# Closing layer norm of the last pass: work moved between Vector, Scalar and GpSimd, with a half-by-half join and Vector statistics for the last unit

A Trainium2 kernel in raw Bass, reviewed for correctness before it was run.

## The reference

~~~python
import math
import jax, jax.numpy as jnp
from jax import lax
import numpy as np
D_MODEL = 1024
BATCH = 1
SEQ = 256
DEPTH = 1
DEC_BATCH = 1
DEC_SEQ = 2048
PAST_LEN = 128
N_ATTN_HEADS = 4
QK_DIM = 64
V_DIM = 2 * QK_DIM
ATTN_WIDTH = N_ATTN_HEADS * V_DIM
QK_WIDTH = N_ATTN_HEADS * 2 * QK_DIM
N_FOURIER_GROUPS = 4
FOURIER_GROUP_DIM = 128
FOURIER_WIDTH = N_FOURIER_GROUPS * FOURIER_GROUP_DIM
MIX_WIDTH = ATTN_WIDTH + FOURIER_WIDTH
IN_WIDTH = 2 * QK_WIDTH + ATTN_WIDTH + FOURIER_WIDTH
D_FF = -(-8 * D_MODEL // (3 * 256)) * 256
ROPE_THETA = 10000.0
Q_BLOCK = 128
LN_EPS = 1e-5
ALPHA = (2 * DEPTH) ** 0.25
BETA = (8 * DEPTH) ** -0.25
N_MOD = 6
kernel_name = 'hymba_fnet_diffattn_deepnorm_encoder'
def _layer_norm(x):
    xf = x.astype(jnp.float32)
    mu = xf.mean(-1, keepdims=True)
    var = jnp.square(xf - mu).mean(-1, keepdims=True)
    return ((xf - mu) * lax.rsqrt(var + LN_EPS)).astype(x.dtype)
def _rms_norm(x):
    xf = x.astype(jnp.float32)
    return (xf * lax.rsqrt(jnp.mean(xf * xf, -1, keepdims=True) + LN_EPS)).astype(x.dtype)
def _rope_tables(seq):
    inv = ROPE_THETA ** (-jnp.arange(0, QK_DIM, 2, dtype=jnp.float32) / QK_DIM)
    ang = jnp.arange(seq, dtype=jnp.float32)[:, None] * inv[None, :]
    return jnp.cos(ang), jnp.sin(ang)
def _apply_rope(x, cos, sin):
    c = cos[None, :, None, None, :]
    s = sin[None, :, None, None, :]
    x1, x2 = jnp.split(x.astype(jnp.float32), 2, axis=-1)
    return jnp.concatenate([x1 * c - x2 * s, x2 * c + x1 * s], axis=-1).astype(x.dtype)
def _diff_attention(q, k, v, lam):
    b, s = q.shape[0], q.shape[1]
    nb = s // Q_BLOCK
    scale = QK_DIM ** -0.5
    qb = q.reshape(b, nb, Q_BLOCK, N_ATTN_HEADS, 2, QK_DIM).transpose(1, 0, 2, 3, 4, 5)
    def block(qi):
        sc = jnp.einsum('bqhcd,bkhcd->bhcqk', qi, k, preferred_element_type=jnp.float32) * scale
        p = jax.nn.softmax(sc, axis=-1)
        w = p[:, :, 0] - lam * p[:, :, 1]
        return jnp.einsum('bhqk,bkhd->bqhd', w.astype(v.dtype), v)
    o = lax.map(block, qb)
    return o.transpose(1, 0, 2, 3, 4).reshape(b, s, N_ATTN_HEADS, V_DIM)
def _fourier_mix(u, w_f):
    b, s, _ = u.shape
    ug = u.reshape(b, s, N_FOURIER_GROUPS, FOURIER_GROUP_DIM).astype(jnp.float32)
    f = jnp.fft.fft2(ug, axes=(1, 3), norm='ortho').real.astype(u.dtype)
    return jnp.einsum('bsgc,gcd->bsgd', f, w_f).reshape(b, s, FOURIER_WIDTH)
def _layer(x, c, l, w_ada, b_ada, w_in, lambda_q1, lambda_k1, lambda_q2, lambda_k2, subln_g,
           w_fourier, w_out, ln1_g, ln1_b, w_gate, w_up, w_down, ln2_g, ln2_b):
    b, s, _ = x.shape
    lambda_init = 0.8 - 0.6 * math.exp(-0.3 * l)
    mod = jnp.einsum('bd,de->be', jax.nn.silu(c), w_ada[l]) + b_ada[l]
    sh1, sc1, g1, sh2, sc2, g2 = jnp.split(mod[:, None, :], N_MOD, axis=-1)
    h = _layer_norm(x) * (1 + sc1) + sh1
    proj = jnp.einsum('bsd,de->bse', h, w_in[l])
    q, k, v, u = jnp.split(proj, [QK_WIDTH, 2 * QK_WIDTH, 2 * QK_WIDTH + ATTN_WIDTH], axis=-1)
    cos, sin = _rope_tables(s)
    q = _apply_rope(q.reshape(b, s, N_ATTN_HEADS, 2, QK_DIM), cos, sin)
    k = _apply_rope(k.reshape(b, s, N_ATTN_HEADS, 2, QK_DIM), cos, sin)
    v = v.reshape(b, s, N_ATTN_HEADS, V_DIM)
    lam = (jnp.exp(jnp.sum(lambda_q1[l].astype(jnp.float32) * lambda_k1[l].astype(jnp.float32)))
           - jnp.exp(jnp.sum(lambda_q2[l].astype(jnp.float32) * lambda_k2[l].astype(jnp.float32)))
           + lambda_init)
    o = _diff_attention(q, k, v, lam)
    o = _rms_norm(o) * subln_g[l] * (1 - lambda_init)
    f = _fourier_mix(u, w_fourier[l])
    mixed = jnp.concatenate([o.reshape(b, s, ATTN_WIDTH), f], axis=-1)
    mix_out = jnp.einsum('bse,ed->bsd', mixed, w_out[l])
    x = _layer_norm(ALPHA * x + (1 + g1) * mix_out) * ln1_g[l] + ln1_b[l]
    h = _layer_norm(x) * (1 + sc2) + sh2
    a = jax.nn.silu(jnp.einsum('bsd,df->bsf', h, w_gate[l])) * jnp.einsum('bsd,df->bsf', h, w_up[l])
    ffn = jnp.einsum('bsf,fd->bsd', a, w_down[l])
    x = _layer_norm(ALPHA * x + (1 + g2) * ffn) * ln2_g[l] + ln2_b[l]
    return x
def setup_inputs(seed: int = 0) -> dict:
    key = jax.random.key(seed)
    ks = jax.random.split(key, 24)
    nrm = lambda k, shape, s: jax.random.normal(k, shape, jnp.float32) * s
    w_in = nrm(ks[4], (DEPTH, D_MODEL, IN_WIDTH), D_MODEL ** -0.5)
    v_scale = jnp.concatenate([jnp.ones((2 * QK_WIDTH,), jnp.float32),
                               jnp.full((ATTN_WIDTH,), BETA, jnp.float32),
                               jnp.ones((FOURIER_WIDTH,), jnp.float32)])
    w_in = w_in * v_scale
    return {
        'x_prompt': nrm(ks[0], (BATCH, SEQ, D_MODEL), 1.0),
        'x_sample': nrm(ks[1], (DEC_BATCH, DEC_SEQ, D_MODEL), 1.0),
        'c_prompt': nrm(ks[2], (BATCH, D_MODEL), 1.0),
        'c_sample': nrm(ks[3], (DEC_BATCH, D_MODEL), 1.0),
        'w_ada': nrm(ks[5], (DEPTH, D_MODEL, N_MOD * D_MODEL), 0.1 * D_MODEL ** -0.5),
        'b_ada': nrm(ks[6], (DEPTH, N_MOD * D_MODEL), 0.01),
        'w_in': w_in,
        'lambda_q1': nrm(ks[7], (DEPTH, QK_DIM), 0.1),
        'lambda_k1': nrm(ks[8], (DEPTH, QK_DIM), 0.1),
        'lambda_q2': nrm(ks[9], (DEPTH, QK_DIM), 0.1),
        'lambda_k2': nrm(ks[10], (DEPTH, QK_DIM), 0.1),
        'subln_g': 1.0 + nrm(ks[11], (DEPTH, V_DIM), 0.02),
        'w_fourier': nrm(ks[12], (DEPTH, N_FOURIER_GROUPS, FOURIER_GROUP_DIM, FOURIER_GROUP_DIM), FOURIER_GROUP_DIM ** -0.5),
        'w_out': nrm(ks[13], (DEPTH, MIX_WIDTH, D_MODEL), BETA * MIX_WIDTH ** -0.5),
        'ln1_g': 1.0 + nrm(ks[14], (DEPTH, D_MODEL), 0.02),
        'ln1_b': nrm(ks[15], (DEPTH, D_MODEL), 0.02),
        'w_gate': nrm(ks[16], (DEPTH, D_MODEL, D_FF), BETA * D_MODEL ** -0.5),
        'w_up': nrm(ks[17], (DEPTH, D_MODEL, D_FF), BETA * D_MODEL ** -0.5),
        'w_down': nrm(ks[18], (DEPTH, D_FF, D_MODEL), BETA * D_FF ** -0.5),
        'ln2_g': 1.0 + nrm(ks[19], (DEPTH, D_MODEL), 0.02),
        'ln2_b': nrm(ks[20], (DEPTH, D_MODEL), 0.02),
    }
def reference(x_prompt, x_sample, c_prompt, c_sample, w_ada, b_ada, w_in, lambda_q1, lambda_k1,
              lambda_q2, lambda_k2, subln_g, w_fourier, w_out, ln1_g, ln1_b, w_gate, w_up, w_down,
              ln2_g, ln2_b):
    y_prompt = x_prompt
    y_sample = x_sample
    for l in range(DEPTH):
        y_prompt = _layer(y_prompt, c_prompt, l, w_ada, b_ada, w_in, lambda_q1, lambda_k1, lambda_q2,
                          lambda_k2, subln_g, w_fourier, w_out, ln1_g, ln1_b, w_gate, w_up, w_down,
                          ln2_g, ln2_b)
        y_sample = _layer(y_sample, c_sample, l, w_ada, b_ada, w_in, lambda_q1, lambda_k1, lambda_q2,
                          lambda_k2, subln_g, w_fourier, w_out, ln1_g, ln1_b, w_gate, w_up, w_down,
                          ln2_g, ln2_b)
    return (y_prompt, y_sample)
_drawn_inputs = setup_inputs
def setup_inputs(seed=0):
    import zlib
    import numpy as np
    out = dict(_drawn_inputs(seed))
    spreads = {}
    factors = {'lambda_q1': 31.712,
     'lambda_k1': 49.64,
     'lambda_q2': 24.467,
     'lambda_k2': 38.392,
     'subln_g': 61.69,
     'ln1_g': 23.651,
     'ln1_b': 23.459,
     'ln2_g': 23.545,
     'ln2_b': 24.214,
     'w_gate': 4.852,
     'w_up': 4.733,
     'w_down': 4.731}
    for name, (base, spread) in spreads.items():
        noise = np.random.default_rng([zlib.crc32(name.encode()), seed]).standard_normal(out[name].shape)
        drawn = base * np.exp(spread * noise) if base else spread * noise
        out[name] = __import__('jax').numpy.asarray(drawn.astype(out[name].dtype))
    for name, factor in factors.items():
        out[name] = (out[name] * factor).astype(out[name].dtype)
    return out
~~~

## The kernel before

This version passed the check below.

Parts that the change does not touch are left out, as marked.

~~~python
from contextlib import ExitStack
import math
import concourse.bass as bass
from concourse import mybir
F32 = mybir.dt.float32
F32R = mybir.dt.float32r
ALU = mybir.AluOpType
ACT = mybir.ActivationFunctionType
AX_X = mybir.AxisListType.X
P = 128
D = 1024
KD = D // P
PROMPT, SAMPLE = 256, 2048
PT, ST = PROMPT // P, SAMPLE // P
NT = PT + ST
HEADS, QK, MAPS = 4, 64, 2
GROUPS = 4
WIDTH = 2048
MOD = 6 * D
FF = 2816
FT = FF // P
EPS = 1e-5
F32_MAX = 3.4028234663852886e38
ALPHA = 2 ** 0.25
LAMBDA_INIT = 0.8 - 0.6
BLOCK_TILES = 6
SH1, SC1, G1, SH2, SC2, G2 = range(6)
class Scope:
# ... lines 29 to 32 left out
    def sb(self, name, shape, dt=F32):
        return self.ctx.enter_context(self.nc.sbuf_tensor(f"{self.tag}_{name}", shape, dt))
    def ps(self, name, shape, dt=F32):
        return self.ctx.enter_context(self.nc.psum_tensor(f"{self.tag}_{name}", shape, dt))
    def sem(self, name):
        self.sems.append(self.nc.alloc_semaphore(f"{self.tag}_{name}"))
# ... lines 39 to 67 left out
LATER = (SH2 * D, SC2 * D, G1 * D, G2 * D)
def project(nc, keep, x, cT, w_ada, b_ada, lam_in, mod_rows, w_in, w_hi, rope, qs_d, ks_d, v_d, up_d, fold_d, b0_d, mid_d, q_landed, k_first, stored):
    with ExitStack() as ctx:
        s = Scope(nc, ctx, "proj")
        NCH = 4
# ... lines 73 to 98 left out
        RING = len(wa)
# ... lines 100 to 118 left out
        PIECES = 4 * KD
# ... lines 120 to 128 left out
        HALVES = 4 * len(LATER)
        SPLIT_AHEAD, NARROW = 18, 12
        ORDER = list(range(PT, NT)) + list(range(PT))
# ... lines 132 to 141 left out
        def _(sp):
# ... lines 143 to 199 left out
            for i in range(KD):
                if i >= RING:
                    sp.wait_ge(ada_w_used, i - RING + 1)
                for half in range(2):
                    part = (SH1, SC1)[half] * D
                    sp.dma_start(wa[i % RING][:, half, :], w_ada[i * P:(i + 1) * P, part:part + D]).then_inc(ada_w_landed[i % RING], 16)
                if i == 1:
                    for r in range(2):
# ... lines 208 to 297 left out
        def _(pool):
            def rstd(t):
                pool.wait_ge(var_done, t + 1)
                nc.gpsimd.tensor_tensor(mv[:, t % 2, 3:4], mv[:, t % 2, 2:3], keep["minus_half"][:], ALU.pow).then_inc(rstd_done, 1)
            def split_l(t):
                pool.wait_ge(hhi_done, t + 1)
# ... lines 304 to 436 left out
        def _(dve):
            half = QK // 2
            def norm(t):
# ... lines 440 to 445 left out
                dve.drain()
                nc.vector.tensor_scalar(mv[:, slot, 2:3], mv[:, slot, 1:2], EPS, None, ALU.add).then_inc(var_done, 1)
                dve.wait_ge(rstd_done, t + 1)
                nc.vector.tensor_scalar(x_in[:, slot, :], x_in[:, slot, :], mv[:, slot, 0:1], mv[:, slot, 3:4],
                                        ALU.subtract, ALU.mult).then_inc(xn_done, 1)
# ... lines 451 to 538 left out
            dve.drain()
            nc.vector.tensor_scalar(lam_s[:, 5:6], lam_s[:, 4:5], -LAMBDA_INIT, None, ALU.add).then_inc(lam_diff, 1)
            norm(0)
            for n in range(3):
# ... lines 543 to 589 left out
SAMPLE_STEPS = HEADS * ST
STEPS = SAMPLE_STEPS + PT
QUADS = SAMPLE_STEPS // 4 + PT
LAST_STEP = STEPS + 9
# ... lines 594 to 613 left out
def ring_order():
    place = {}
    for N in range(LAST_STEP):
        C = N - 2
# ... lines 618 to 638 left out
def attention(nc, keep, w_hi, q_landed, k_first, left, qs_d, ks_d, v_d, att_d, ahead, up_d, tab_p, w_f, chan):
    with ExitStack() as ctx:
        s = Scope(nc, ctx, "att")
        SC = QK ** -0.5
        HALF = ST // 2 * P
# ... lines 644 to 769 left out
        def _(pe):
# ... lines 771 to 811 left out
            def sum_values(m, chunk):
                if chunk == 0:
                    N = last_of(m)
# ... lines 815 to 834 left out
            for N in range(LAST_STEP):
                C = N - 2
# ... lines 837 to 851 left out
        def _(act):
# ... lines 853 to 883 left out
            for N in range(LAST_STEP):
                C = N - 2
                for g in range(4):
# ... lines 887 to 891 left out
                    for m in quads_with(turned_in, N) if g == 1 else ():
                        take(("y", m))
                        if m >= 2:
                            act.wait_ge(zs_done, m - 1)
                        nc.scalar.activation(y[:, m % 2, :, :], ring[:], ACT.Copy, scale=keep["lam_scale"][:, 0:1]).then_inc(ring_read, 1)
                    for m in quads_with(lambda m: turned_in(m) + 2, N) if g == 3 else ():
                        take(("z", m))
                        if m >= 2:
                            act.wait_ge(*split_of(m - 2))
                        nc.scalar.activation(f_raw[:, m % 2, :], ring[:], ACT.Copy, scale=keep["subln_g"][:, 0:1]).then_inc(ring_read, 1)
                    E, mp, h = (N, 0, g - 2) if g >= 2 else (N - 1, 1, g)
                    if live(E) and h < halves_of(E):
# ... lines 904 to 907 left out
        def _(pool):
            pool.wait_ge(ready, 1)
            def bounds(m):
                pool.wait_ge(ratio_done, last_of(m) + 1)
                if m >= 4:
                    pool.wait_ge(var_done, m - 3)
                pool.drain()
                nc.gpsimd.tensor_tensor(scaled[:], total[:, m % 2, 0, :], keep["lam_scale"][:].to_broadcast([P, 4]), ALU.mult)
# ... lines 916 to 920 left out
            def squares(m):
                pool.wait_ge(ring_read, place["y", m] + 1)
                if m:
                    pool.wait_ge(var_done, m)
                nc.gpsimd.tensor_tensor(y2[:], y[:, m % 2], y[:, m % 2], ALU.mult).then_inc(y2_done, 1)
            def rescale(m):
                slot = m % 2
                pool.wait_ge(var_done, m + 1)
                nc.gpsimd.tensor_tensor(rstd[:, slot], var[:, slot], halves[:], ALU.pow)
                pool.drain()
# ... lines 931 to 956 left out
        def _(dve):
# ... lines 958 to 968 left out
            def negate(N, mp):
                dve.drain()
                at_n = peak[:, N % 2, mp]
                if is_prompt(N):
                    nc.vector.tensor_scalar(at_n[:, 4:8], at_n[:, 0:4], -SC, None, ALU.mult).then_inc(peak_done, 1)
                else:
                    nc.vector.tensor_scalar(at_n[:, 4:5], at_n[:, 0:1], at_n[:, 1:2], -SC, ALU.max, ALU.mult).then_inc(peak_done, 1)
            def ratios(B):
# ... lines 977 to 993 left out
                dve.drain()
            def weigh(B, half):
                if is_prompt(B):
                    parts = [(slice(i * PROMPT, (i + 1) * PROMPT), i) for i in (2 * half, 2 * half + 1)]
                else:
                    parts = [(slice(half * HALF, (half + 1) * HALF), 0)]
                for cols, i in parts:
                    m = nc.vector.scalar_tensor_tensor(e0[:, B % 3, cols], e1[:, B % 2, cols], ratio[:, B % 2, i:i + 1],
                                                       e0[:, B % 3, cols], ALU.mult, ALU.add)
                m.then_inc((w_done, w2_done)[half], 1)
            def variance(m):
                slot = m % 2
                if is_late(m):
# ... lines 1007 to 1018 left out
                dve.drain()
                nc.vector.tensor_scalar(var[:, slot], var[:, slot], 1e-30, None, ALU.max).then_inc(var_done, 1)
            def split_out(m):
                dve.wait_ge(ring_read, place["z", m] + 1)
# ... lines 1023 to 1051 left out
FFN_ORDER = list(range(PT, NT)) + list(range(PT))
OPERANDS = 7
H_B11, H_T2, H_T3, H_B21, H_T4, H_T1, H_B22 = range(OPERANDS)
CHUNKS = PT + 4 * 4
PROMPT_SET = -1
# ... lines 1057 to 1062 left out
def fourier_to_end(nc, keep, ahead, x, fold_d, b0_d, mid_d, up_d, tab_p, tab_s, signs, att_d, w_out, mod_rows, ln1_g, ln1_b, x1_d, h7_d,
                   a_d, dn7_d, out_d, w_gu, w_dn, ln2_g, ln2_b, y):
    with ExitStack() as ctx:
        s = Scope(nc, ctx, "tail")
        W = GROUPS * P
# ... lines 1068 to 1131 left out
        BLOCKS, TILES, PARTS = NT // BLOCK_TILES, BLOCK_TILES, FT // 2
        PAIRS = TILES // 2
        HALF = PAIRS * P
        CHUNKS7 = OPERANDS * PAIRS
        RINGS = (14, 8, 8)
        PHASES = 2 * PARTS * BLOCKS
        A_ORDER = ((0, 0), (1, 0), (1, 1), (0, 1))
# ... lines 1139 to 1150 left out
        FIRST_DOWN = OPERANDS * PHASES
        PASS_PAIRS = (4, 3, 4)
        FIRST_PAIR = (0, 4, 7)
        QUEUE = NT // 2
        UNITS = 3 * QUEUE
        STAGE = 7
        W_AT = ((14336, 15360, 16384), (23552, 24576, 25600), (18432, 19456, 26624), (28672, 7168, 8192),
                (29696, 30720, 31744), (33792, 34816, 11264), (12288, 13312, 21504))
        A_AT = (10240, 17408, 27648, 9216, 32768, 20480, 22528)
        W_FREE = ((0, 0, 0, 2), (0, 0, 0, 4), (2, 2, 1, 6), (2, 3, 3, 7), (4, 4, 4, 3), (5, 5, 6, 5), (7, 7, 7, 7))
        A_FREE = (0, 1, 2, 3, 5, 6, 7)
        PIECES = [(c, p, t) for c, ts in ((0, (0, 1, 2, 3)), (1, (0, 1, 2)), (2, (3,)), (2, (0, 1, 2))) for p in range(OPERANDS) for t in ts]
        stage = cut_plain(13824, 512, "i", i=STAGE)
        a_in = [plain[:, at + i * 512:at + (i + 1) * 512] for at in (0, 4096) for i in range(4)] + [ahead[:, i, :] for i in range(4)]
        SLOTS = len(a_in)
        SUM_PLACE = ((1, 1), (0, 1), (1, 0))
        outs = [cut_plain(at, 512, "c d", c=2, d=2) for at in (2048, 10240, 15360)]
        back = [cut_plain(at, D, "c", c=2) for at in (6144, 8192)]
        gate2 = plain[:, 12288:12288 + D]
        norm_g, norm_b = (plain[:, 13312 + i * D:13312 + (i + 1) * D] for i in range(2))
        mv = s.sb("mv", [P, 4, 7])
        raw_landed, io_landed, alt_landed = s.sem("raw_landed"), s.sem("io_landed"), s.sem("alt_landed")
        wsum_done = s.sem("wsum_done")
        whi_done, wlo_done = s.sem("whi_done"), s.sem("wlo_done")
        h_landed = [s.sem(f"h_landed{i}") for i in range(14)]
        hhi_done, hlo_pool, hlo_dve = s.sem("hhi_done"), s.sem("hlo_pool"), s.sem("hlo_dve")
        prod_done, x_done, silu_done = s.sem("prod_done"), s.sem("x_done"), s.sem("silu_done")
        part_taken = s.sem("part_taken")
        mult_done = s.sem("mult_done")
        a_stored = [s.sem("a_stored0"), s.sem("a_stored1")]
        dnt_landed, t_done, t_stored = s.sem("dnt_landed"), s.sem("t_done"), s.sem("t_stored")
        stage_landed = [s.sem(f"stage_landed{i}") for i in range(STAGE)]
        w2hi_done, w2lo_pool, w2lo_dve = s.sem("w2hi_done"), s.sem("w2lo_pool"), s.sem("w2lo_dve")
        asum_done, s_stored = s.sem("asum_done"), s.sem("s_stored")
        a2_landed = [s.sem(f"a2_landed{i}") for i in range(SLOTS)]
        a2hi_done, a2lo_done = s.sem("a2hi_done"), s.sem("a2lo_done")
        down_done, first_done, taken = s.sem("down_done"), s.sem("first_done"), s.sem("taken")
        back_landed = [s.sem("back_landed0"), s.sem("back_landed1")]
        out_stored = [s.sem(f"out_stored{i}") for i in range(3)]
        row2_landed, gate2_landed = s.sem("row2_landed"), s.sem("gate2_landed")
        joined, var_done, rstd_done, normed = s.sem("final_done"), s.sem("var_done"), s.sem("rstd_done"), s.sem("normed")
        scaled, y_done = s.sem("scaled"), s.sem("y_done")
        block = ctx.enter_context(nc.Block())
        def parts(step, first=0):
            for G in range(first, BLOCKS * PARTS):
                step(G // PARTS, G % PARTS, G)
        def place_of(F):
            return "io" if F == 2 else "alt" if F > 2 and F % 2 == 0 else "raw"
        def raw_rows(F, i):
            return {"io": io[:, i, :], "alt": alt[:, i, :], "raw": raw[:, i, :, :].rearrange("p h c -> p (h c)")}[place_of(F)]
        def raw_block(F, i, h):
            return raw_rows(F, i)[:, h * 512:(h + 1) * 512]
        def raw_ready(F):
            sem = {"io": io_landed, "alt": alt_landed, "raw": raw_landed}[place_of(F)]
            return sem, 32 * sum(place_of(f) == place_of(F) for f in range(F + 1))
        def sums_of(F):
            return (both, less) if F else (io[:, 0, :512], io[:, 0, 512:])
# ... lines 1208 to 1214 left out
        END = PARTS * BLOCKS - 1
# ... lines 1216 to 1276 left out
        def out_bank(n):
            return bank[:, ring_place(FIRST_DOWN + n), :]
        def out_place(u):
            return (u - 2 * QUEUE) % 3 if u >= 2 * QUEUE else u % 2
        def stored_by(u):
            n = u - 2 * QUEUE
            done = 16 * (u // 2 + 1) if n < 0 else 16 * QUEUE * (n % 3 < 2) + 32 * (n // 3 + 1)
            return out_stored[out_place(u)], done
        def back_ready(u):
            return back_landed[u % 2], 16 * sum(2 if v < QUEUE else 1 for v in range(u % 2, u + 1, 2))
        def gate2_ready(u):
            return gate2_landed, 16 * (2 * pass_of(u) + 1 + (u % QUEUE == QUEUE - 1))
        def pieces_read():
            return [piece_low(len(PIECES) - 1), piece_low(len(PIECES) - 2)]
        def tile_number(u, c):
            return 2 * (u - 2 * QUEUE) + 1 - c
        def out_row(u, c):
            return outs[out_place(u)][:, c].rearrange("p d z -> p (d z)")
        def low_half(b, j, q):
# ... lines 1296 to 1318 left out
        def _(sp):
# ... lines 1320 to 1459 left out
            def store_out(u):
                c, q = divmod(u, QUEUE)
                sp.wait_ge(joined, 2 * (u + 1))
                sp.dma_start(out_d[c, q], outs[out_place(u)][:].rearrange("p c d z -> p (c d z)")).then_inc(stored_by(u)[0], 16)
            def load_back(u):
                c, q = divmod(u, QUEUE)
# ... lines 1466 to 1471 left out
                elif u < 2 * QUEUE + 2:
                    sp.wait_ge(joined, 2 * (u - 1))
                else:
                    sp.wait_ge(var_done, 2 * (u - 2 * QUEUE - 1))
                if c:
                    sp.wait_ge(*stored_by(u - QUEUE))
                    sp.dma_start(back[u % 2][:].rearrange("p c z -> p (c z)"), out_d[c - 1, q]).then_inc(back_landed[u % 2], 16)
                else:
                    for i in range(2):
                        sp.dma_start(back[u % 2][:, i, :], x1_d[FFN_ORDER[2 * q + i]]).then_inc(back_landed[u % 2], 16)
            def load_gate2(u):
                if u:
                    sp.wait_ge(joined, 2 * u)
                row = int(u % QUEUE != QUEUE - 1)
                sp.dma_start(gate2, mod_rows[row:row + 1, G2 * D:(G2 + 1) * D].to_broadcast([P, D])).then_inc(gate2_landed, 16)
            def rows_of_the_norm():
                for done in pieces_read():
                    sp.wait_ge(*done)
                sp.dma_start(norm_g, ln2_g.to_broadcast([P, D])).then_inc(row2_landed, 16)
                sp.dma_start(norm_b, ln2_b.to_broadcast([P, D])).then_inc(row2_landed, 16)
            def finish(u):
                for c in (1, 0):
                    sp.wait_ge(y_done, tile_number(u, c) + 1)
                    sp.dma_start(y[FFN_ORDER[2 * (u - 2 * QUEUE) + c]], out_row(u, c)).then_inc(stored_by(u)[0], 16)
            load_chunk(1)
            sp.dma_start(b0_raw, b0_d).then_inc(small_landed, 16)
# ... lines 1498 to 1605 left out
            for i in range(3):
                sp.wait_ge(*stored_by(UNITS - 1 - i))
        @block.scalar
        def _(act):
# ... lines 1610 to 1667 left out
            def normalise1(t):
                act.wait_ge(rstd2_done, t + 1)
                nc.scalar.activation(x1_n[:], x1[:, t % 2, :], ACT.Identity, bias=mv1[:, 1, t % 2, 5:6],
                                     scale=mv1[:, 1, t % 2, 3:4]).then_inc(n2_done, 1)
            def split_w(F, j):
                if j == 0:
# ... lines 1674 to 1725 left out
            def first_of_unit(u):
# ... lines 1727 to 1734 left out
                else:
                    act.wait_ge(*stored_by(u - 3))
                nc.scalar.activation(outs[out_place(u)][:, 0, 0, :], out_bank(OPERANDS * u), ACT.Copy).then_inc(first_done, 1)
            def moments(u, c):
                n = tile_number(u, c)
                tile, at, unused = out_row(u, c), mv[:, n % 4, :], back[u % 2][:, c, :]
                act.wait_ge(joined, 2 * (2 * QUEUE) + n + 1)
                nc.scalar.activation(unused, tile, ACT.Copy, accum_out=at[:, 0:1])
                act.drain()
                nc.scalar.activation(at[:, 4:5], at[:, 0:1], ACT.Copy, scale=-1.0 / D)
                act.drain()
                nc.scalar.activation(unused, tile, ACT.Square, bias=at[:, 4:5], accum_out=at[:, 1:2]).then_inc(var_done, 1)
            def normalise(u, c):
                n = tile_number(u, c)
                tile, at = out_row(u, c), mv[:, n % 4, :]
                act.wait_ge(rstd_done, n // 2 + 1)
                nc.scalar.activation(tile, tile, ACT.Identity, bias=at[:, 5:6], scale=at[:, 3:4]).then_inc(normed, 1)
            for i in range(CHUNKS):
                split_chunk(i)
                if i == 0:
                    act.wait_ge(chan_done, 1)
                    for tr in range(2):
                        nc.scalar.activation(chan_hi[:, tr, :], bank[:, 4 + tr, :], ACT.Copy).then_inc(chi_done, 1)
                if i == 1:
                    act.wait_ge(small_landed, 16 * 3)
                    nc.scalar.activation(across, across_raw, ACT.Copy).then_inc(signs_done, 1)
                    nc.scalar.activation(b0_hi, b0_raw, ACT.Copy).then_inc(b0hi_done, 1)
                    act.wait_ge(mid_summed, 1)
                    nc.scalar.activation(mid_hi[:], bank[:, 6, 0:2 * GROUPS].rearrange("p (g c) -> p g c", c=2), ACT.Copy).then_inc(midhi_done, 1)
                for part in (PROMPT_SET, 0, 1, 2):
                    if i == last_chunk(part) + 2:
# ... lines 1766 to 1797 left out
            def step(b, part, G):
                F = 2 * G
# ... lines 1800 to 1833 left out
                    split_h(b + 1, 1)
            parts(step)
            for u in range(UNITS):
                c = pass_of(u)
                for j in range(OPERANDS):
                    if j == 0:
                        first_of_unit(u)
                    if u + 1 < UNITS:
                        split_a2(u + 1, j)
                    if c < 2 and u % QUEUE == QUEUE - 1:
                        for m in pieces_of(c + 1, j, (0, 1, 2)):
                            split_piece(m)
                    if u == QUEUE + 1 + j:
                        split_piece(piece_at(2, j, 3))
                    if u > 2 * QUEUE:
                        if j in (1, 2):
                            moments(u - 1, 2 - j)
                        if j in (4, 5):
                            normalise(u - 1, 5 - j)
            for c in (1, 0):
                moments(UNITS - 1, c)
            for c in (1, 0):
                normalise(UNITS - 1, c)
        @block.gpsimd
        def _(pool):
            def split_table(i):
                pool.wait_ge(tabhi_done, i + 1)
                nc.gpsimd.tensor_tensor(tab_lo[:, i % 2, :], tab_raw[i % 3], tab_hi[:, i % 2, :].bitcast(F32),
                                        ALU.subtract).then_inc(tablo_done, 1)
            def split_wo(k):
                pool.wait_ge(wo_hi_done, k + 1)
                nc.gpsimd.tensor_tensor(wo_lo[:, k, :], wo_raw[:, k % 2, :], wo_hi[:, k, :].bitcast(F32),
                                        ALU.subtract).then_inc(wo_lo_done, 1)
            def split_m(t):
                pool.wait_ge(mhi_done, t + 1)
                nc.gpsimd.tensor_tensor(m_lo[:, t % 2, HEADS:, :], f_of(t), m_hi[:, t % 2, HEADS:, :].bitcast(F32),
                                        ALU.subtract).then_inc(mlo_done, 1)
            def rstd1(t):
                pool.wait_ge(var1_done, t + 1)
                nc.gpsimd.tensor_tensor(mv1[:, 0, t % 2, 3:4], mv1[:, 0, t % 2, 2:3], keep["minus_half"][:],
                                        ALU.pow).then_inc(rstd1_done, 1)
            def rstd2(t):
                pool.wait_ge(var2_done, t + 1)
                nc.gpsimd.tensor_scalar(mv1[:, 1, t % 2, 2:3], mv1[:, 1, t % 2, 1:2], 1.0 / D, EPS, ALU.mult, ALU.add)
                pool.drain()
                nc.gpsimd.tensor_tensor(mv1[:, 1, t % 2, 3:4], mv1[:, 1, t % 2, 2:3], keep["minus_half"][:], ALU.pow)
                pool.drain()
                nc.gpsimd.tensor_tensor(mv1[:, 1, t % 2, 5:6], mv1[:, 1, t % 2, 4:5], mv1[:, 1, t % 2, 3:4],
# ... lines 1882 to 1896 left out
            def split_h(b, j):
                for q in range(PAIRS):
                    if q in on_vector(b, j):
                        continue
                    r = chunk_of(b, j, q)
                    pool.wait_ge(hhi_done, r + 1)
                    src = h_in(b, PAIRS * j + q).rearrange("p (k t) -> p k t", t=P)
                    cols = slice(q * P, (q + 1) * P)
                    nc.gpsimd.tensor_tensor(h_lo(b, j)[:, :, cols], src, h_hi(b, j)[:, :, cols].bitcast(F32), ALU.subtract).then_inc(hlo_pool, 1)
            def split_piece(m):
                c, p, t = PIECES[m]
                pool.wait_ge(w2hi_done, m + 1)
                hi, lo = w2(p, t)
                nc.gpsimd.tensor_tensor(lo, stage[:, m % STAGE, :], hi.bitcast(F32), ALU.subtract).then_inc(w2lo_pool, 1)
            def split_a2(u, p):
                pool.wait_ge(a2hi_done, OPERANDS * u + p + 1)
                hi, lo = a2(p, u)
                nc.gpsimd.tensor_tensor(lo, a2_raw(p, u), hi.bitcast(F32), ALU.subtract).then_inc(a2lo_done, 1)
            def rstd(u):
                n = tile_number(u, 1)
                at = mv[:, n % 4:n % 4 + 2, :]
                pool.wait_ge(var_done, n + 2)
                nc.gpsimd.tensor_scalar(at[:, :, 2], at[:, :, 1], 1.0 / D, EPS, ALU.mult, ALU.add)
                pool.drain()
                nc.gpsimd.tensor_tensor(at[:, :, 3], at[:, :, 2], at[:, :, 6], ALU.pow)
                pool.drain()
                nc.gpsimd.tensor_tensor(at[:, :, 5], at[:, :, 4], at[:, :, 3], ALU.mult).then_inc(rstd_done, 1)
            def scale(u, c):
                pool.wait_ge(normed, tile_number(u, c) + 1)
                pool.wait_ge(row2_landed, 32)
                tile = out_row(u, c)
                nc.gpsimd.tensor_tensor(tile, tile, norm_g, ALU.mult).then_inc(scaled, 1)
            nc.gpsimd.memset(mv[:, :, 6], -0.5)
            for i in range(CHUNKS):
                split_table(i)
                if i % 2 and 0 <= i // 2 - 1 < KD:
                    split_wo(i // 2 - 1)
            split_m(0)
            split_m(1)
            for t in range(NT - 1):
                if 2 <= t + 1 < NT:
                    split_m(t + 1)
                for j in {14: (0, 1, 2, 3), 15: (4, 5, 6)}.get(t, ()):
                    split_w(0, j)
                if t == NT - 2:
                    split_h(0, 0)
                rstd1(t)
# ... lines 1944 to 1952 left out
            def step(b, part, G):
                F = 2 * G
# ... lines 1955 to 1968 left out
                    if G == 0 and j == 4:
                        rstd2(NT - 1)
                if opens_next(b, part):
                    split_h(b + 1, 0)
                    split_h(b + 1, 1)
            parts(step)
            for u in range(UNITS):
                c = pass_of(u)
                for j in range(OPERANDS):
                    if u + 1 < UNITS:
                        split_a2(u + 1, j)
                    if c < 2 and u % QUEUE == QUEUE - 1:
                        split_piece(piece_at(c + 1, j, 2))
                    if u == QUEUE + 1 + j:
                        split_piece(piece_at(2, j, 3))
                    if u > 2 * QUEUE + 1 and j == 0:
                        scale(u - 2, 0)
                    if u > 2 * QUEUE and j == 3:
                        rstd(u - 1)
                    if u > 2 * QUEUE and j == 6:
                        scale(u - 1, 1)
            scale(UNITS - 2, 0)
            rstd(UNITS - 1)
        @block.tensor
        def _(pe):
            def sums(i):
                part, k = chunk_place(i)
                base = first_bank(part)
                if k == 0:
                    if part == 0:
                        pe.wait_ge(clo_done, 2)
                    if part == 1:
                        pe.wait_ge(fp_done, GROUPS)
                    if part == 2:
                        pe.wait_ge(direct_done, GROUPS)
                    if part == 3:
                        pe.wait_ge(combined, 1)
                pe.wait_ge(tablo_done, i + 1)
                pe.wait_ge(oplo_done, i + 1)
                for g in range(GROUPS):
                    if part == 0 and k == 0 and g >= 2:
                        pe.wait_ge((midlo_done, mid_out)[g - 2], 1)
                    rows = slice(g * P, (g + 1) * P)
                    dst = bank[:, base + g, :]
                    stop = k == (PT - 1 if part == PROMPT_SET else 3)
# ... lines 2014 to 2023 left out
            def channels(dst, tr, g, hi, lo, start, stop):
                rows = slice(g * P, (g + 1) * P)
                nc.tensor.matmul(dst, chan_hi[:, tr, rows], hi, start=start, stop=False)
                nc.tensor.matmul(dst, chan_hi[:, tr, rows], lo, start=False, stop=False)
                return nc.tensor.matmul(dst, chan_lo[:, tr, rows], hi, start=False, stop=stop)
            def mix_channels(part):
                for g in range(GROUPS):
                    pe.wait_ge(slo_done, GROUPS * (part + 1) + g + 1)
                    if part == PROMPT_SET:
                        for tr in range(2):
                            cols = slice(tr * PROMPT, (tr + 1) * PROMPT)
                            m = channels(bank[:, first_bank(part) + g, 0:PROMPT], tr, g, sum_hi[:, g, cols], sum_lo[:, g, cols],
                                         tr == 0, tr == 1)
# ... lines 2037 to 2044 left out
            def mix_middle():
# ... lines 2046 to 2049 left out
                m.then_inc(mid_mixed, 1)
            def products(t, half):
                slot = t % 2
                if half == 0:
                    pe.wait_ge(m_landed[slot], 32 * (t // 2 + 1))
                    if t < 2:
# ... lines 2056 to 2058 left out
                else:
                    pe.wait_ge(mlo_done, t + 1)
                for k in range(4 * half, 4 * half + 4):
                    if t == 0:
                        pe.wait_ge(wo_lo_done, k + 1)
                    for c in range(2):
                        cols = slice(c * 512, (c + 1) * 512)
                        dst = acc[:, slot, c, :]
                        nc.tensor.matmul(dst, m_hi[:, slot, k, :], wo_hi[:, k, cols], start=(k == 0), stop=False)
# ... lines 2068 to 2152 left out
        def _(dve):
# ... lines 2154 to 2190 left out
            def variance1(slot, src):
# ... lines 2192 to 2195 left out
                dve.drain()
                nc.vector.tensor_scalar(mv1[:, 0, slot, 2:3], mv1[:, 0, slot, 1:2], EPS, None, ALU.add).then_inc(var1_done, 1)
            def operands(t):
                dve.wait_ge(h2_done, t + 2)
# ... lines 2200 to 2248 left out
            def split_h(b, j):
                for q in on_vector(b, j):
                    r = chunk_of(b, j, q)
                    dve.wait_ge(hhi_done, r + 1)
                    src = h_in(b, PAIRS * j + q).rearrange("p (k t) -> p k t", t=P)
                    cols = slice(q * P, (q + 1) * P)
                    nc.vector.tensor_tensor(h_lo(b, j)[:, :, cols], src, h_hi(b, j)[:, :, cols].bitcast(F32), ALU.subtract).then_inc(hlo_dve, 1)
            def turn_down(t):
# ... lines 2257 to 2309 left out
            def take_product(u, p):
                tile = outs[out_place(u)]
                c11, c12, c21, c22 = (tile[:, c, d, :] for c in range(2) for d in range(2))
                src = out_bank(OPERANDS * u + p)
# ... lines 2314 to 2318 left out
                dst, first = ((c12, c11), (c22, c12), (c11, c11), (c21, c22), (c12, c12), (c12, c12))[p - 1]
                nc.vector.tensor_tensor(dst, first, src, ALU.add).then_inc(taken, 1)
                dve.drain()
            def join(u, c):
                if c:
                    dve.wait_ge(*back_ready(u))
                    dve.wait_ge(*gate2_ready(u))
                tile = out_row(u, c)
                nc.vector.tensor_tensor(tile, tile, gate2, ALU.mult)
                dve.drain()
                if pass_of(u):
                    nc.vector.tensor_tensor(tile, tile, back[u % 2][:, c, :], ALU.add).then_inc(joined, 1)
                else:
                    nc.vector.scalar_tensor_tensor(tile, back[u % 2][:, c, :], ALPHA, tile, ALU.mult, ALU.add).then_inc(joined, 1)
            def shift(u, c):
                dve.wait_ge(scaled, tile_number(u, c) + 1)
                tile = out_row(u, c)
                nc.vector.tensor_tensor(tile, tile, norm_b, ALU.add).then_inc(y_done, 1)
            def last_shift(u, c):
                dve.wait_ge(normed, tile_number(u, c) + 1)
                tile = out_row(u, c)
                nc.vector.tensor_tensor(tile, tile, norm_g, ALU.mult)
                dve.drain()
                nc.vector.tensor_tensor(tile, tile, norm_b, ALU.add).then_inc(y_done, 1)
            for i in range(CHUNKS):
                split_op(i)
                if i == 0:
                    for tr in range(2):
                        dve.wait_ge(chi_done, tr + 1)
                        nc.vector.tensor_tensor(chan_lo[:, tr, :], bank[:, 4 + tr, :], chan_hi[:, tr, :].bitcast(F32),
                                                ALU.subtract).then_inc(clo_done, 1)
                if i == 1:
                    dve.wait_ge(b0hi_done, 1)
                    nc.vector.tensor_tensor(b0_lo, b0_raw, b0_hi.bitcast(F32), ALU.subtract).then_inc(b0lo_done, 1)
                    dve.wait_ge(midhi_done, 1)
                    nc.vector.tensor_tensor(mid_lo[:], bank[:, 6, 0:2 * GROUPS].rearrange("p (g c) -> p g c", c=2),
                                            mid_hi[:].bitcast(F32), ALU.subtract).then_inc(midlo_done, 1)
                for part in (PROMPT_SET, 0, 1, 2):
                    if i == last_chunk(part) + 2:
                        split_sums(part)
# ... lines 2359 to 2385 left out
            def step(b, part, G):
                F = 2 * G
# ... lines 2388 to 2448 left out
                if G == END:
                    beside(5)
                    beside(6)
                if opens_next(b, part):
                    split_h(b + 1, 0)
                    split_h(b + 1, 1)
            parts(step)
            for u in range(UNITS):
                c = pass_of(u)
                for j in range(OPERANDS):
                    if j:
                        take_product(u, j)
                    if c < 2 and u % QUEUE == QUEUE - 1:
                        for m in pieces_of(c + 1, j, (0, 1)):
                            split_piece(m)
                    if u > 2 * QUEUE + 1 and j in (1, 2):
                        shift(u - 2, 2 - j)
                    if j > 4:
                        join(u, 6 - j)
            for c in (1, 0):
                shift(UNITS - 2, c)
            for c in (1, 0):
                last_shift(UNITS - 1, c)
def layer(nc, a):
    def scratch(name, shape, dt=F32):
        return nc.dram_tensor(name, shape, dt, kind="Internal").ap()
    mod_rows = scratch("scr_mod_rows", [2, MOD])
    qs_d, ks_d = (scratch("scr_" + n, [HEADS, 2, MAPS, QK, NT * P]) for n in ("qs_d", "ks_d"))
    v_d = scratch("scr_v_d", [NT, P, 512])
    up_d = scratch("scr_up_d", [PT, P, 512])
    fold_d = scratch("scr_fold_d", [4, 4, P, 512])
    b0_d = scratch("scr_b0_d", [1, 512])
    mid_d = scratch("scr_mid_d", [P, 512])
    att_d = scratch("scr_att_d", [2, HEADS, P, NT * P])
    x1_d = scratch("scr_x1_d", [NT, P, D])
    a_d = scratch("scr_a_d", [NT // 2, OPERANDS, P, FT // 2, P])
    dn7_d = scratch("scr_dn7_d", [FT // 2, 4, P, 512])
    out_d = scratch("scr_out_d", [2, NT // 2, P, 2 * D])
# ... lines 2487 to 2516 left out
def constants():
# ... lines 2518 to 2520 left out
    for first, n in ((0, PT), (PT, ST)):
        ang = np.arange(n * P, dtype=np.float32)[:, None] * inv[None, :]
        c, s = np.cos(ang), np.sin(ang)
        rope[first:first + n, :, 0] = np.concatenate([c, c], 1).reshape(n, P, QK)
        rope[first:first + n, :, 1] = np.concatenate([-s, s], 1).reshape(n, P, QK)
    rope[PT:] = rope[PT:].reshape(SAMPLE, 2, QK)[sample_rows()].reshape(ST, P, 2, QK)
    j = np.arange(SAMPLE // 4)
    scale = (SAMPLE * P) ** -0.5
    tab_s = np.zeros((4, SAMPLE // 4, SAMPLE // 4), np.float32)
    for par in range(2):
        turn = 2 * np.pi * (np.outer(j, 2 * j + par) % SAMPLE) / SAMPLE
        tab_s[2 * par], tab_s[2 * par + 1] = np.cos(turn) * scale, np.sin(turn) * scale
    tab_s[3, 0] = (1 - 2 * (j % 2)) * scale
    signs = np.stack([1 - 2 * (j % 2), 1 - 2 * (j // 2 % 2)]).astype(np.float32) * np.float32(scale)
    m = np.arange(PROMPT)
    turn = 2 * np.pi * (np.outer(m, m) % PROMPT) / PROMPT
# ... lines 2537 to 2542 left out
def kernel(**inputs):
# ... lines 2544 to 2562 left out
    args = {k: nc.dram_tensor(f"in_{k}", v.shape, F32, kind="ExternalInput").ap() for k, v in arrays.items()}
    y = nc.dram_tensor("y", (NT, P, D), F32, kind="ExternalOutput").ap()
# ... lines 2565 to 2572 left out
~~~

## The change

The change shortens the tail of the kernel. For most tiles the second norm's scale and shift both run on Vector, one GpSimd `rstd` runs per tile, and Scalar's `moments` and `normalise` start one step earlier. In the last unit each quarter of the output is joined as soon as its last product is taken, and its mean and variance come from `bn_stats` and `bn_aggr` on Vector instead of two Scalar passes. GpSimd, idle by then, takes the scale and shift of tile (UNITS-2, 0) so that Vector can finish the last unit.

~~~diff
--- before.py
+++ after.py
@@ -1168,8 +1168,9 @@
         back = [cut_plain(at, D, "c", c=2) for at in (6144, 8192)]
         gate2 = plain[:, 12288:12288 + D]
         norm_g, norm_b = (plain[:, 13312 + i * D:13312 + (i + 1) * D] for i in range(2))
         mv = s.sb("mv", [P, 4, 7])
+        stats2 = s.sb("stats2", [P, 2, 2, 6])
         raw_landed, io_landed, alt_landed = s.sem("raw_landed"), s.sem("io_landed"), s.sem("alt_landed")
         wsum_done = s.sem("wsum_done")
         whi_done, wlo_done = s.sem("whi_done"), s.sem("wlo_done")
         h_landed = [s.sem(f"h_landed{i}") for i in range(14)]
@@ -1188,9 +1189,9 @@
         back_landed = [s.sem("back_landed0"), s.sem("back_landed1")]
         out_stored = [s.sem(f"out_stored{i}") for i in range(3)]
         row2_landed, gate2_landed = s.sem("row2_landed"), s.sem("gate2_landed")
         joined, var_done, rstd_done, normed = s.sem("final_done"), s.sem("var_done"), s.sem("rstd_done"), s.sem("normed")
-        scaled, y_done = s.sem("scaled"), s.sem("y_done")
+        y_done = s.sem("y_done")
         block = ctx.enter_context(nc.Block())
         def parts(step, first=0):
             for G in range(first, BLOCKS * PARTS):
                 step(G // PARTS, G % PARTS, G)
@@ -1746,9 +1747,9 @@
                 nc.scalar.activation(unused, tile, ACT.Square, bias=at[:, 4:5], accum_out=at[:, 1:2]).then_inc(var_done, 1)
             def normalise(u, c):
                 n = tile_number(u, c)
                 tile, at = out_row(u, c), mv[:, n % 4, :]
-                act.wait_ge(rstd_done, n // 2 + 1)
+                act.wait_ge(rstd_done, n + 1)
                 nc.scalar.activation(tile, tile, ACT.Identity, bias=at[:, 5:6], scale=at[:, 3:4]).then_inc(normed, 1)
             for i in range(CHUNKS):
                 split_chunk(i)
                 if i == 0:
@@ -1845,14 +1846,12 @@
                             split_piece(m)
                     if u == QUEUE + 1 + j:
                         split_piece(piece_at(2, j, 3))
                     if u > 2 * QUEUE:
-                        if j in (1, 2):
-                            moments(u - 1, 2 - j)
-                        if j in (4, 5):
-                            normalise(u - 1, 5 - j)
-            for c in (1, 0):
-                moments(UNITS - 1, c)
+                        if j in (0, 1):
+                            moments(u - 1, 1 - j)
+                        if j in (3, 4):
+                            normalise(u - 1, 4 - j)
             for c in (1, 0):
                 normalise(UNITS - 1, c)
         @block.gpsimd
         def _(pool):
@@ -1911,22 +1910,33 @@
             def split_a2(u, p):
                 pool.wait_ge(a2hi_done, OPERANDS * u + p + 1)
                 hi, lo = a2(p, u)
                 nc.gpsimd.tensor_tensor(lo, a2_raw(p, u), hi.bitcast(F32), ALU.subtract).then_inc(a2lo_done, 1)
-            def rstd(u):
-                n = tile_number(u, 1)
-                at = mv[:, n % 4:n % 4 + 2, :]
-                pool.wait_ge(var_done, n + 2)
-                nc.gpsimd.tensor_scalar(at[:, :, 2], at[:, :, 1], 1.0 / D, EPS, ALU.mult, ALU.add)
+            def rstd(u, c):
+                n = tile_number(u, c)
+                at = mv[:, n % 4, :]
+                pool.wait_ge(var_done, n + 1)
+                nc.gpsimd.tensor_scalar(at[:, 2:3], at[:, 1:2], 1.0 / D, EPS, ALU.mult, ALU.add)
                 pool.drain()
-                nc.gpsimd.tensor_tensor(at[:, :, 3], at[:, :, 2], at[:, :, 6], ALU.pow)
+                nc.gpsimd.tensor_tensor(at[:, 3:4], at[:, 2:3], at[:, 6:7], ALU.pow)
                 pool.drain()
-                nc.gpsimd.tensor_tensor(at[:, :, 5], at[:, :, 4], at[:, :, 3], ALU.mult).then_inc(rstd_done, 1)
-            def scale(u, c):
+                nc.gpsimd.tensor_tensor(at[:, 5:6], at[:, 4:5], at[:, 3:4], ALU.mult).then_inc(rstd_done, 1)
+            def last_rstd(u, c):
+                n = tile_number(u, c)
+                at = mv[:, n % 4, :]
+                pool.wait_ge(var_done, n + 1)
+                nc.gpsimd.tensor_scalar(at[:, 2:3], at[:, 1:2], EPS, None, ALU.add)
+                pool.drain()
+                nc.gpsimd.tensor_tensor(at[:, 3:4], at[:, 2:3], at[:, 6:7], ALU.pow)
+                pool.drain()
+                nc.gpsimd.tensor_scalar(at[:, 5:6], at[:, 0:1], at[:, 3:4], -1.0, ALU.mult, ALU.mult).then_inc(rstd_done, 1)
+            def scale_and_shift2(u, c):
                 pool.wait_ge(normed, tile_number(u, c) + 1)
                 pool.wait_ge(row2_landed, 32)
                 tile = out_row(u, c)
-                nc.gpsimd.tensor_tensor(tile, tile, norm_g, ALU.mult).then_inc(scaled, 1)
+                nc.gpsimd.tensor_tensor(tile, tile, norm_g, ALU.mult)
+                pool.drain()
+                nc.gpsimd.tensor_tensor(tile, tile, norm_b, ALU.add).then_inc(y_done, 1)
             nc.gpsimd.memset(mv[:, :, 6], -0.5)
             for i in range(CHUNKS):
                 split_table(i)
                 if i % 2 and 0 <= i // 2 - 1 < KD:
@@ -1980,16 +1990,13 @@
                     if c < 2 and u % QUEUE == QUEUE - 1:
                         split_piece(piece_at(c + 1, j, 2))
                     if u == QUEUE + 1 + j:
                         split_piece(piece_at(2, j, 3))
-                    if u > 2 * QUEUE + 1 and j == 0:
-                        scale(u - 2, 0)
-                    if u > 2 * QUEUE and j == 3:
-                        rstd(u - 1)
-                    if u > 2 * QUEUE and j == 6:
-                        scale(u - 1, 1)
-            scale(UNITS - 2, 0)
-            rstd(UNITS - 1)
+                    if u > 2 * QUEUE and j in (1, 2):
+                        rstd(u - 1, 2 - j)
+            scale_and_shift2(UNITS - 2, 0)
+            for c in (1, 0):
+                last_rstd(UNITS - 1, c)
         @block.tensor
         def _(pe):
             def sums(i):
                 part, k = chunk_place(i)
@@ -2330,17 +2337,29 @@
                     nc.vector.tensor_tensor(tile, tile, back[u % 2][:, c, :], ALU.add).then_inc(joined, 1)
                 else:
                     nc.vector.scalar_tensor_tensor(tile, back[u % 2][:, c, :], ALPHA, tile, ALU.mult, ALU.add).then_inc(joined, 1)
             def shift(u, c):
-                dve.wait_ge(scaled, tile_number(u, c) + 1)
-                tile = out_row(u, c)
-                nc.vector.tensor_tensor(tile, tile, norm_b, ALU.add).then_inc(y_done, 1)
-            def last_shift(u, c):
                 dve.wait_ge(normed, tile_number(u, c) + 1)
+                dve.wait_ge(row2_landed, 32)
                 tile = out_row(u, c)
                 nc.vector.tensor_tensor(tile, tile, norm_g, ALU.mult)
                 dve.drain()
                 nc.vector.tensor_tensor(tile, tile, norm_b, ALU.add).then_inc(y_done, 1)
+            def join_half(u, c, d):
+                if (c, d) == (0, 0):
+                    dve.wait_ge(*back_ready(u))
+                    dve.wait_ge(*gate2_ready(u))
+                half = outs[out_place(u)][:, c, d, :]
+                cols = slice(d * 512, (d + 1) * 512)
+                nc.vector.tensor_tensor(half, half, gate2[:, cols], ALU.mult)
+                dve.drain()
+                nc.vector.tensor_tensor(half, half, back[u % 2][:, c, cols], ALU.add).then_inc(joined, 1)
+                dve.drain()
+                nc.vector.bn_stats(stats2[:, c, d, :], half)
+            def variance(u, c):
+                n = tile_number(u, c)
+                dve.drain()
+                nc.vector.bn_aggr(mv[:, n % 4, 0:2], stats2[:, c, :, :]).then_inc(var_done, 1)
             for i in range(CHUNKS):
                 split_op(i)
                 if i == 0:
                     for tr in range(2):
@@ -2460,16 +2479,31 @@
                         take_product(u, j)
                     if c < 2 and u % QUEUE == QUEUE - 1:
                         for m in pieces_of(c + 1, j, (0, 1)):
                             split_piece(m)
-                    if u > 2 * QUEUE + 1 and j in (1, 2):
-                        shift(u - 2, 2 - j)
-                    if j > 4:
-                        join(u, 6 - j)
+                    if u == UNITS - 1:
+                        if j == 3:
+                            join_half(u, 0, 0)
+                            shift(u - 1, 1)
+                        if j == 4:
+                            join_half(u, 1, 0)
+                        if j == 5:
+                            join_half(u, 1, 1)
+                            variance(u, 1)
+                        if j == 6:
+                            join_half(u, 0, 1)
+                            variance(u, 0)
+                    else:
+                        if u > 2 * QUEUE + 1 and j == 0:
+                            shift(u - 2, 0)
+                        if u > 2 * QUEUE and j == 4:
+                            shift(u - 1, 1)
+                        if j > 4:
+                            join(u, 6 - j)
+                    if u == UNITS - 1 and j == 0:
+                        shift(u - 2, 0)
             for c in (1, 0):
-                shift(UNITS - 2, c)
-            for c in (1, 0):
-                last_shift(UNITS - 1, c)
+                shift(UNITS - 1, c)
 def layer(nc, a):
     def scratch(name, shape, dt=F32):
         return nc.dram_tensor(name, shape, dt, kind="Internal").ap()
     mod_rows = scratch("scr_mod_rows", [2, MOD])
~~~

## The check

The check is the build for the chip, then a run in the instruction-level simulator with its race detector on. The run must end, and the outputs must be finite and agree with the reference within bounds. The ways it can end:

A. it passes
B. a data race: two accesses to the same memory (SBUF, PSUM or DRAM) that nothing orders, a PSUM bank conflict among them
C. a semaphore race: a wait that different increments can meet, or an increment or clear that is not ordered with a wait and can change what the wait sees
D. deadlock or hang: instructions wait on each other for ever, whether the build finds the cycle, the simulator stops, or the run times out
E. NaN or inf turns up in an output or on the way
F. wrong values: finite, but they differ from the reference by more than the check allows
G. a read of memory that was never written or still holds another tile's data, or an access out of bounds
H. the build refuses the kernel: no space, an operand or instruction that the hardware rules do not allow, or a check of the builder such as low-precision accumulation
I. the chip stops the program with an error

## The review, before the run

The sizes are QUEUE = 9, UNITS = 27 and last pass u = 18..26. `tile_number` gives n = 0..17, with c = 1 first.

**`y_done` (least trusted).** Before the change only Vector incremented it. Now Vector's `shift` and GpSimd's `scale_and_shift2(UNITS - 2, 0)` both do. The sync engine's `finish` waits by count: `sp.wait_ge(y_done, tile_number(u, c) + 1)`. That is sound only if increments arrive in tile order.
- Vector does n = 13 at (u=26, j=0), n = 14 at (26, j=3) after `join_half(u, 0, 0)`, then n = 16 and 17 after the loop. GpSimd does n = 15.
- 15 before 16 is ordered. GpSimd's increment precedes the drains in `last_rstd(26, 1)`, then `rstd_done` 17, `normed` 17 and Vector's `shift(26, 1)`.
- For 14 before 15 no ordering is found. GpSimd waits for `normed` >= 16 and `row2_landed`. `normed` 16 is Scalar's `normalise(25, 0)` at (26, j=4), which needs `rstd_done` 16, `var_done` 16 and `joined` 52.
- `joined` 52 is Vector's `join(25, 0)`, which comes before both `shift(24, 0)` and `shift(25, 1)`. In unit 26 Scalar has no split left that could wait on Vector's later progress.
- Vector's n = 14 sits behind `take_product(26, 3)` and the gate and back loads.
- So `finish(25)`'s wait for 15 can be met by GpSimd's increment for n = 15 while Vector still writes `out_row(25, 1)`. The wait for 14 in `finish(24)` is exposed in the same way.
- For `hlo_pool`/`hlo_dve` and `w2lo_pool`/`w2lo_dve` the kernel gives each engine its own count. Here it does not.

**`var_done`.** It too has two incrementers now: Scalar for n <= 15, Vector for 16 and 17. `variance(26, 1)` follows `shift(25, 1)`, which waits for `normed` 15. Scalar issues that after `moments(25, 0)`, so 16 precedes 17. `load_back` asks for at most 14. Safe.

**`joined`.** Units up to 25 give 52, and unit 26 adds four. The largest visible waits are `load_gate2(26)` and `moments(25, 0)`, both 52. Safe.

**`rstd_done`, `normed`.** There is one increment per tile in tile order, and the `n + 1` waits match.

**Early join.** By the table in `take_product`, c11 gets its last product at p = 3, c21 at 4 and c12 at 6. c22 takes its last at 5 if the hidden lines add product 5 to it, as the two-by-two recombination requires. The join order (0,0), (1,0), (1,1), (0,1) at j = 3..6 matches. No later product reads a joined quarter.

**Back and gate rows.** `join_half(u, 0, 0)` waits for `back_ready` and `gate2_ready` before the first read, and the other quarters follow in order. `moments(25)` overwrites `back[1]` while unit 26 uses `back[0]`. Safe.

**Statistics.** The chunks are 512 wide with drains before `bn_stats` and `bn_aggr`. `last_rstd` adds EPS to a true variance and forms -mean·rstd in column 5. Scalar normalises in place only after that tile's `var_done`. `mv` slots 0 and 1 last served n = 12 and 13, whose `normed` has passed. The numerics look right.

**Deadlock.** `moments` at j = 0 needs the previous unit's join. `shift(u-1, 1)` at j = 4 needs `normalise` at j = 3, which needs GpSimd's `rstd` at j = 1, whose splits Scalar made at j <= 1. No cycle found. The sync engine's hidden order is unchanged, and Vector finishes shifts no later than before in the steps it waits on.

**Coverage and space.** Vector covers n = 0..14, 16 and 17, and GpSimd covers 15. `stats2` adds 96 bytes per partition. All reads of `norm_g` and `norm_b` follow `row2_landed` >= 32.

A: 12%, B: 9%, C: 69%, D: 3%, E: 1%, F: 2%, G: 1%, H: 2%, I: 1%.

Forecast: C

## The result

The version failed with a semaphore race.

~~~text
SemaphoreRace: Pool (I-18165) increments semaphore 231:tail_y_done from 14 to 15 and is not ordered after SP (I-12927)'s wait for it >= 14, which can be met by DVE (I-32779) (incremented it to 14) and also by this update: on hardware the wait may pass after either.
~~~

## The repair

A later version passed the same check. Against the failing version:

~~~diff
--- before.py
+++ after.py
@@ -1184,19 +1184,19 @@
         w2hi_done, w2lo_pool, w2lo_dve = s.sem("w2hi_done"), s.sem("w2lo_pool"), s.sem("w2lo_dve")
         asum_done, s_stored = s.sem("asum_done"), s.sem("s_stored")
         a2_landed = [s.sem(f"a2_landed{i}") for i in range(SLOTS)]
         a2hi_done, a2lo_done = s.sem("a2hi_done"), s.sem("a2lo_done")
         down_done, first_done, taken = s.sem("down_done"), s.sem("first_done"), s.sem("taken")
         back_landed = [s.sem("back_landed0"), s.sem("back_landed1")]
         out_stored = [s.sem(f"out_stored{i}") for i in range(3)]
         row2_landed, gate2_landed = s.sem("row2_landed"), s.sem("gate2_landed")
         joined, var_done, rstd_done, normed = s.sem("final_done"), s.sem("var_done"), s.sem("rstd_done"), s.sem("normed")
-        y_done = s.sem("y_done")
+        y_done, y_pool = s.sem("y_done"), s.sem("y_pool")
         block = ctx.enter_context(nc.Block())
         def parts(step, first=0):
             for G in range(first, BLOCKS * PARTS):
                 step(G // PARTS, G % PARTS, G)
         def place_of(F):
             return "io" if F == 2 else "alt" if F > 2 and F % 2 == 0 else "raw"
         def raw_rows(F, i):
             return {"io": io[:, i, :], "alt": alt[:, i, :], "raw": raw[:, i, :, :].rearrange("p h c -> p (h c)")}[place_of(F)]
         def raw_block(F, i, h):
@@ -1486,19 +1486,20 @@
                 row = int(u % QUEUE != QUEUE - 1)
                 sp.dma_start(gate2, mod_rows[row:row + 1, G2 * D:(G2 + 1) * D].to_broadcast([P, D])).then_inc(gate2_landed, 16)
             def rows_of_the_norm():
                 for done in pieces_read():
                     sp.wait_ge(*done)
                 sp.dma_start(norm_g, ln2_g.to_broadcast([P, D])).then_inc(row2_landed, 16)
                 sp.dma_start(norm_b, ln2_b.to_broadcast([P, D])).then_inc(row2_landed, 16)
             def finish(u):
                 for c in (1, 0):
-                    sp.wait_ge(y_done, tile_number(u, c) + 1)
+                    n = tile_number(u, c)
+                    sp.wait_ge(*((y_pool, 1) if n == NT - 3 else (y_done, n + (n < NT - 3))))
                     sp.dma_start(y[FFN_ORDER[2 * (u - 2 * QUEUE) + c]], out_row(u, c)).then_inc(stored_by(u)[0], 16)
             load_chunk(1)
             sp.dma_start(b0_raw, b0_d).then_inc(small_landed, 16)
             sp.dma_start(mid_raw, mid_d).then_inc(small_landed, 16)
             sp.dma_start(across_raw, signs[0:1, :]).then_inc(small_landed, 16)
             for i in range(2, CHUNKS):
                 load_chunk(i)
                 if i % 2 and i // 2 - 1 < KD:
                     load_wo(i // 2 - 1)
@@ -1929,19 +1930,19 @@
                 nc.gpsimd.tensor_tensor(at[:, 3:4], at[:, 2:3], at[:, 6:7], ALU.pow)
                 pool.drain()
                 nc.gpsimd.tensor_scalar(at[:, 5:6], at[:, 0:1], at[:, 3:4], -1.0, ALU.mult, ALU.mult).then_inc(rstd_done, 1)
             def scale_and_shift2(u, c):
                 pool.wait_ge(normed, tile_number(u, c) + 1)
                 pool.wait_ge(row2_landed, 32)
                 tile = out_row(u, c)
                 nc.gpsimd.tensor_tensor(tile, tile, norm_g, ALU.mult)
                 pool.drain()
-                nc.gpsimd.tensor_tensor(tile, tile, norm_b, ALU.add).then_inc(y_done, 1)
+                nc.gpsimd.tensor_tensor(tile, tile, norm_b, ALU.add).then_inc(y_pool, 1)
             nc.gpsimd.memset(mv[:, :, 6], -0.5)
             for i in range(CHUNKS):
                 split_table(i)
                 if i % 2 and 0 <= i // 2 - 1 < KD:
                     split_wo(i // 2 - 1)
             split_m(0)
             split_m(1)
             for t in range(NT - 1):
                 if 2 <= t + 1 < NT:
~~~

## Which parts matter

Each of these was run through the same check:

- only the part of the repair at lines 1193 to 1193 (from `y_done = s.sem("y_done")`) of the failing version: failed with a semaphore race, as before
- the repair without its part at lines 1495 to 1495 (from `sp.wait_ge(y_done, tile_number(u, c) + 1)`) of the failing version: deadlocked ("DeadlockException: Deadlock detected! / simulate(): machine quiescent with 5 timeline(s) still parked — deadlock: /   core 0 I-12935: parked on SemWait { wait: SyncWait { sync_type: semaphore, id: 231, ant_name: Some("tail_y_done"), wait_mode: sem_ge_imm, wait_value: Some(18), wait_reg: None }, receive_overhead_ns: 0 }")
- the repair without its part at lines 1938 to 1938 (from `nc.gpsimd.tensor_tensor(tile, tile, norm_b, ALU.add).then_inc(y_done, `) of the failing version: failed with a semaphore race, as before

## Why

The fault is that one counting semaphore, `y_done`, gains a second incrementer. The waiter reads the count as "all tiles up to n are ready". Before the change only Vector raised it. After the change Vector raises it in `shift`, and GpSimd raises it once, through `scale_and_shift2(UNITS - 2, 0)`. The waiter is still `sp.wait_ge(y_done, tile_number(u, c) + 1)` in `finish`.

With QUEUE = 9 and UNITS = 27, `tile_number(u, c)` is 2·(u − 18) + 1 − c. Vector's increments come in this order:
- n = 0..12 by unit 25;
- n = 13, `shift(24, 0)`, at (u = 26, j = 0);
- n = 14, `shift(25, 1)`, at (26, j = 3), behind `join_half(26, 0, 0)`;
- n = 16 and n = 17 after the loop.

GpSimd's single increment is for n = 15.

GpSimd's increment waits for `normed` >= 16. That comes from Scalar's `normalise(25, 0)`, which needs `rstd_done` 16, `var_done` 16 and `joined` 52. The last is Vector's `join(25, 0)`, at (25, j = 6). This chain ends before Vector's shifts of n = 13 and n = 14, and no line shown ties GpSimd's increment to either.

The message fits this. A wait for 14 is n = 13, that is `finish(24)` with c = 0. The Vector update that makes the count 14 is the shift of n = 13. GpSimd's update could equally be the fourteenth, and nothing places it after the wait.

The words "from 14 to 15" say more. When GpSimd's update was handled, Vector had not yet counted n = 14. The fifteenth increment was therefore for tile 15, while `finish(25)` with c = 1 takes a count of 15 to mean that tile 14 is ready. That wait is open to the same mistake, although the tool named the wait for 14.

The repair gives GpSimd its own semaphore, `y_pool`, and `finish` chooses by tile. For n = NT − 3 = 15 it waits for `y_pool` >= 1. Otherwise it waits for `y_done` >= n + 1 if n < 15, and >= n if n is 16 or 17. Vector makes 15 increments for n = 0..14, then the sixteenth for n = 16 and the seventeenth for n = 17. Each count now has one engine behind it, raising it in the order in which it is read. This cures the fault, because each wait names an event that only the right writer can cause.

The partial runs decide which parts act:
- The declaration alone leaves the race.
- With GpSimd still incrementing `y_done`, the race also remains, so moving that increment is what removes it.
- With the increment moved but `finish` unchanged, the run deadlocks. Vector's last increment, after its unit loop, brings `y_done` to 17 and none follows. The sync engine's `finish(26)` with c = 0 asks for 18 and stays parked. The arithmetic in `finish` is therefore needed too.

`var_done` also has two incrementers, Scalar for n <= 15 and Vector for 16 and 17. The repair leaves it alone and passes. There Vector's `variance(26, 1)` follows `shift(25, 1)`, which waits for `normed` 15, and Scalar issues that only after `moments(25, 0)`. The half joins, `bn_stats`/`bn_aggr` and `last_rstd` are also unchanged, and the repair passes with them.

The evidence does not settle whether a store in the failing run actually read an unfinished tile. Keeping all shifts on Vector, as before the change, should also remove the race (not run).

## On a chip

Harm is possible on a chip: the store of tile 14 can start on GpSimd's increment for tile 15 while Vector is still applying `norm_g` and `norm_b` to `out_row(25, 1)`, so that wrong values reach `y`. This rests on the code, on the tool's statement that on hardware the wait may pass after either update, and on the Trainium skill's "Trainium Architecture — The Big Picture", by which engines run in parallel and are ordered only through semaphores. How often it would strike is not shown.

## The review in hindsight

The review named the fault and the letter. The deciding step was to list who increments `y_done` for each tile and then to look for a chain from Vector's earlier tiles to GpSimd's increment: "For 14 before 15 no ordering is found." It followed GpSimd's wait back to `joined` 52 and saw that this comes before both `shift(24, 0)` and `shift(25, 1)`.

It put the wait for 15 first and the wait for 14 second, noting that the latter "is exposed in the same way". The tool reported the wait for 14, but its count "from 14 to 15" bears out the order the review feared for 15.

Its separate treatment of `var_done` also held. It found two incrementers there with an ordering between them and called it safe, and the repaired version keeps that arrangement and passes.

## What to carry to other kernels

When work on one tile moves to another engine, list every incrementer of each semaphore that the work signals. If a waiter reads the count as "tiles up to n are done", every increment for a later tile must be ordered after the increments for those tiles. `var_done` here has two incrementers with such a chain, and the check passed it; where no chain can be found, give the second engine its own semaphore. Then recount every wait on the old one: moving the increment without changing the waits left a wait for 18 against 17 increments, and a deadlock.
